# A change to a kernel

A Trainium2 kernel in raw Bass. Each change is traced through the code before it is run; then its result is given, and at the end why.

## The inputs

From the reference program:

~~~python
D_MODEL = 1024
BATCH = 1
SEQ = 128
DEPTH = 4
DEC_BATCH = 1
DEC_SEQ = 128
PAST_LEN = 128
GRID_W = 64
N_MIXERS = 3
N_POOL_LAYERS = (DEPTH + 2) // 3
N_ATTN_LAYERS = (DEPTH + 1) // 3
N_FOURIER_LAYERS = DEPTH // 3
POOL_WINDOWS = (2, 4, 8, 16)
POOL_GROUPS = 4
POOL_CH = D_MODEL // POOL_GROUPS
HEAD_DIM = 64
N_HEADS = D_MODEL // HEAD_DIM
WIN_ROWS = 8
WIN_COLS = 16
FOURIER_GROUPS = 4
N_EXPERTS = 16
N_EXPERT_GROUPS = 4
EXPERTS_PER_GROUP = N_EXPERTS // N_EXPERT_GROUPS
TOP_K = 2
D_EXPERT = 512
EPS = 1e-6
ATTN_SCALE = HEAD_DIM ** -0.5
kernel_name = 'hybrid_pool_natten_fourier_moe_dit_step'
_drawn_inputs = setup_inputs
def setup_inputs(seed: int = 0) -> dict:
    key = jax.random.key(seed)
    kk = jax.random.split(key, 24)
    D = D_MODEL
    def nrm(k, shape, s):
        return jax.random.normal(k, shape, jnp.float32) * s
    return {
        'x_prompt': nrm(kk[0], (BATCH, SEQ, D), 1.0),
        'x_sample': nrm(kk[1], (DEC_BATCH, DEC_SEQ, D), 1.0),
        'cache_k': nrm(kk[2], (DEC_BATCH, N_ATTN_LAYERS, PAST_LEN, N_HEADS, HEAD_DIM), 1.0),
        'cache_v': nrm(kk[3], (DEC_BATCH, N_ATTN_LAYERS, PAST_LEN, N_HEADS, HEAD_DIM), 1.0),
        'c': nrm(kk[4], (DEC_BATCH, D), 1.0),
        'c_ctx': nrm(kk[5], (D,), 1.0),
        'ada_w': nrm(kk[6], (DEPTH, D, 6 * D), 0.5 * D ** -0.5),
        'ada_b': nrm(kk[7], (DEPTH, 6 * D), 0.01),
        'norm1_g': 1.0 + nrm(kk[8], (DEPTH, D), 0.1),
        'norm2_g': 1.0 + nrm(kk[9], (DEPTH, D), 0.1),
        'pool_w': nrm(kk[10], (N_POOL_LAYERS, POOL_GROUPS, POOL_CH, POOL_CH), POOL_CH ** -0.5),
        'pool_scale': 1.0 + nrm(kk[11], (N_POOL_LAYERS, D), 0.1),
        'attn_wqkv': nrm(kk[12], (N_ATTN_LAYERS, D, 3 * D), D ** -0.5),
        'attn_wo': nrm(kk[13], (N_ATTN_LAYERS, D, D), D ** -0.5),
        'attn_rpb': nrm(kk[14], (N_ATTN_LAYERS, N_HEADS, 2 * WIN_ROWS - 1, 2 * WIN_COLS - 1), 0.1),
        'fourier_w': nrm(kk[15], (N_FOURIER_LAYERS, D, D), D ** -0.5),
        'router_w': nrm(kk[16], (D, N_EXPERTS), D ** -0.5),
        'router_b': nrm(kk[17], (N_EXPERTS,), 0.01),
        'moe_w_gate': nrm(kk[18], (DEPTH, N_EXPERTS, D, D_EXPERT), D ** -0.5),
        'moe_w_up': nrm(kk[19], (DEPTH, N_EXPERTS, D, D_EXPERT), D ** -0.5),
        'moe_w_down': nrm(kk[20], (DEPTH, N_EXPERTS, D_EXPERT, D), D_EXPERT ** -0.5),
        'final_norm_g': 1.0 + nrm(kk[21], (D,), 0.1),
    }
def setup_inputs(seed=0):
    import zlib
    import numpy as np
    out = dict(_drawn_inputs(seed))
    spreads = {}
    factors = {}
    for name, (base, spread) in spreads.items():
        noise = np.random.default_rng([zlib.crc32(name.encode()), seed]).standard_normal(out[name].shape)
        drawn = base * np.exp(spread * noise) if base else spread * noise
        out[name] = __import__('jax').numpy.asarray(drawn.astype(out[name].dtype))
    for name, factor in factors.items():
        out[name] = (out[name] * factor).astype(out[name].dtype)
    return out
~~~

## The kernel

This version passes the check below. Parts that the changes do not touch are left out, as marked.

~~~python
from contextlib import ExitStack
import numpy as np
import concourse.bass as bass
from concourse import mybir
F32 = mybir.dt.float32
F32R = mybir.dt.float32r
I32 = mybir.dt.int32
ALU = mybir.AluOpType
ACT = mybir.ActivationFunctionType
AX_X = mybir.AxisListType.X
P = 128
D = 1024
DB = D // P
SEQ = 128
NSEQ = 2
T = NSEQ * SEQ
DEPTH = 4
HEADS = 16
HD = 64
PAIRS = HEADS // 2
E = 16
GROUP = 4
# ... lines 23 to 34 left out
NU = len(UNITS)
# ... lines 36 to 55 left out
PE_ONEHOT_TURN, PE_GATES = 12, 13
ONEHOT_COPIED, GATES_COPIED = 16, 15
NEXT_ONEHOT = 24
PE_GATHER = {NU - 7: [0], NU - 6: [1], NU - 5: [2, 3], NU - 4: [4], NU - 3: [5], NU - 2: [6], NU - 1: [7]}
# ... lines 60 to 65 stand in the diff
ADA_PER = ADA_CHUNKS // NG
ADA_SLOTS = 2
PE_ADA = {7: 0, 15: 1, 22: 2, 28: 3, 34: 4, 40: 5}
PE_ADA_TURN = {11: 0, 18: 1, 25: 2, 31: 3, 37: 4, 43: 5}
# ... lines 70 to 79 left out
def host_constants():
# ... lines 81 to 85 left out
    base[:, C_HALVES:C_HALVES + SLOTS] = (i[:, None] % SLOTS) == np.arange(SLOTS)[None, :]
    base[:, C_IOTA:C_IOTA + P] = (i % SLOTS)[None, :]
    base[:, C_LIMITS:C_LIMITS + 3] = SLOTS * np.arange(1, 4)[None, :]
    j = np.arange(GROUP)
    base[:, C_BEFORE:C_BEFORE + 16] = (j[None, :] < j[:, None]).reshape(1, 16)
    base[:, C_AFTER:C_AFTER + 16] = (j[None, :] > j[:, None]).reshape(1, 16)
    pool = np.zeros((P, 4, P), np.float32)
# ... lines 93 to 99 stand in the diff
    ok = (cq[None, :] >= start[:, None]) & (cq[None, :] < start[:, None] + WIN_COLS)
    attn[:, 0, :] = np.where(ok, 0.0, MASKED)
    attn[i, 1, (i // GRID_W) * GRID_W + GRID_W - 1 - cq] = 1.0
    four = np.zeros((P, 2 * P + 2 * 512), np.float32)
    wn = 2 * np.pi * np.outer(i, i) / SEQ
    four[:, 0:P] = np.cos(wn) / np.sqrt(SEQ)
    four[:, P:2 * P] = -np.sin(wn) / np.sqrt(SEQ)
    c = np.arange(256)
    wc = 2 * np.pi * np.outer(c, c) / 256
    both = np.concatenate([np.cos(wc), np.sin(wc)], axis=1) / 16.0
    four[:, 2 * P:] = both.reshape(2, P, 512).transpose(1, 0, 2).reshape(P, 1024)
    return {"k_base": base, "k_pool": pool.reshape(P, 512), "k_attn": attn.reshape(P, 256), "k_four": four}
def build(nc, x_prompt, x_sample, cache_k, cache_v, c, c_ctx, ada_w, ada_b, norm1_g, norm2_g, pool_w,
# ... lines 113 to 116 left out
    with ctx:
        def sb(name, shape, dt=F32, stack=ctx):
            return stack.enter_context(nc.sbuf_tensor(name, shape, dt))
        def sem(name):
            return ctx.enter_context(nc.semaphore(name))
        xT = sb("xT", [P, DB, T])
        hT = sb("hT", [P, DB, T])
# ... lines 124 to 133 left out
        amul = sb("amul", [P, DB, NSEQ])
        pcoef = sb("pcoef", [P, DB, NSEQ])
        ms = sb("ms", [P, T])
        rstd = sb("rstd", [P, T])
        newton = sb("newton", [P, T])
# ... lines 139 to 148 left out
        before = const[:, C_BEFORE:C_BEFORE + 16]
        after = const[:, C_AFTER:C_AFTER + 16]
# ... lines 151 to 169 left out
        with ExitStack() as mix:
# ... lines 171 to 176 left out
            ckT = sb("ckT", [P, DB, SEQ], F32, mix)
            knew = sb("knew", [P, D], F32, mix)
            bias = sb("bias", [P, HEADS, P], F32, mix)
            oT = sb("oT", [P, DB, T], F32, mix)
            soft = sb("soft", [P, 2, 2, 3 * P], F32, mix)
            pT = sb("pT", [P, 2, 2, 3 * P], F32, mix)
            kattn = sb("kattn", [P, 2, P], F32, mix)
            mstat = sb("mstat", [P, 2, 3, 4], F32, mix)
            rpad = sb("rpad", [HEADS, 3, P], F32, mix)
# ... lines 186 to 194 stand in the diff
            sb("work3", [P, DB, T], F32, mix3)
            sb("wm3", [P, WM_RING, DB, WM_COLS], F32, mix3)
            ftok = sb("ftok", [P, NSEQ, 4, 512], F32, mix3)
            fT = sb("fT", [P, DB, T], F32, mix3)
            kfour = sb("kfour", [P, 2 * P + 1024], F32, mix3)
        with ExitStack() as mix4:
            sb("work4", [P, DB, T], F32, mix4)
# ... lines 202 to 220 left out
        ps = ctx.enter_context(nc.psum_tensor("ps", [P, 8, 512], F32))
        B_G, B_U, B_Y, B_T, B_A, B_M = 0, 1, 2, 4, 5, 7
        bias_dram = nc.dram_tensor("bias_rows", [HEADS, 3, P], F32, kind="Internal").ap()
# ... lines 224 to 228 left out
        s_xq = sem("s_xq")
        s_sq = sem("s_sq")
        s_ss = sem("s_ss")
        s_ms = sem("s_ms")
        s_rt = sem("s_rt")
        s_n1 = sem("s_n1")
        s_n2 = sem("s_n2")
        s_hq = sem("s_hq")
# ... lines 237 to 252 left out
        s_ga = sem("s_ga")
        s_gev = sem("s_gev")
        s_god = sem("s_god")
# ... lines 256 to 270 left out
        s_ada = sem("s_ada")
        s_adac = sem("s_adac")
        s_adat = sem("s_adat")
# ... lines 274 to 281 stand in the diff
        s_qkve = sem("s_qkve")
        s_qkvo = sem("s_qkvo")
        s_bias = sem("s_bias")
        s_pad = sem("s_pad")
        s_flip = sem("s_flip")
        s_biass = sem("s_biass")
# ... lines 288 to 306 left out
        KINDS = [l % 3 for l in range(DEPTH)]
# ... lines 308 to 310 left out
        KC_AFTER = [32, 80, 96, 128]
        def quarter(t, q):
            return t[:, 2 * q:2 * q + 2, :]
        def per_token(v, q):
            return v[:, 2 * q:2 * q + 2, :].unsqueeze(3).to_broadcast([P, 2, NSEQ, SEQ])
        def by_seq(t):
            return t.rearrange("p d (s t) -> p d s t", s=NSEQ)
# ... lines 318 to 321 left out
        def _(sp):
# ... lines 323 to 326 left out
            def load_units(l, e, q):
                kind, _, i = UNITS[2 * q]
                slot = q % RAW
                if kind == "gu":
                    rows = slice(i * P, (i + 2) * P)
                    for n, w in enumerate((moe_w_gate, moe_w_up)):
                        sp.dma_start(raw[:, slot, :, n * F:(n + 1) * F],
                                     w[l, e, rows, :].rearrange("(b p) f -> p b f", p=P)).then_inc(s_raw[slot], 16)
# ... lines 335 to 343 left out
            for l in range(DEPTH):
                def group(k):
                    it = base + k
# ... lines 347 to 353 left out
                    for q in range(PAIR_LOADS):
                        if q in ADA_LOADED:
                            ada_chunk(ADA_LOADED[q])
                        sp.wait_ge(s_lo, it * NU + 2 * q + 2)
# ... lines 358 to 372 left out
        def _(pool):
# ... lines 374 to 393 left out
            for dst, src in loads:
                pool.dma_start(dst, src).then_inc(s_load, 16)
            def weight_tile(name, i):
# ... lines 397 to 399 left out
                src = {"qkv": attn_wqkv, "wo": attn_wo, "four": fourier_w}[name][0]
                pool.dma_start(wm[:, n % WM_RING, :, :],
                               src.rearrange("(b p) n -> p b n", p=P)[:, :, i * WM_COLS:(i + 1) * WM_COLS]
                               ).then_inc(s_wm[n % WM_RING], 16)
            for l in range(DEPTH):
                pool.wait_ge(s_xq, 4 * (2 * l) + 4)
                if KINDS[l] == 0:
                    j = l // 3
                    if l == 0:
# ... lines 409 to 416 stand in the diff
                    pool.dma_start(kattn[:, :, :], k_attn).then_inc(s_kc, 16)
                    pool.dma_start(ck[:, :], cache_k[0, 0].rearrange("m h d -> m (h d)")).then_inc(s_kc, 16)
                    pool.dma_start(cv[:, :], cache_v[0, 0].rearrange("m h d -> m (h d)")).then_inc(s_kc, 16)
                    nc.gpsimd.memset(rpad[:, :, :], 0.0).then_inc(s_pad, 1)
                    pool.wait_ge(s_pad, 1)
                    pool.dma_start(rpad[:, :, 48:79], attn_rpb[0, :, WIN_ROWS - 2:WIN_ROWS + 1, :]).then_inc(s_bias, 16)
                    pool.wait_ge(s_bias, 16)
                    pool.dma_start(bias_dram, rpad[:, :, :]).then_inc(s_bias, 16)
                    pool.wait_ge(s_bias, 32)
                    for r in range(2):
                        for kr in range(2):
                            src = bass.AP(tensor=bias_dram.tensor, offset=(kr - r + 1) * P,
# ... lines 429 to 431 left out
                            pool.dma_start(dst, src).then_inc(s_bias, 16)
# ... lines 433 to 442 left out
                else:
                    pool.dma_start(kfour[:, :], k_four).then_inc(s_kc, 16)
# ... lines 445 to 447 left out
                nc.gpsimd.memset(hT[:, :, :], 0.0).then_inc(s_acc0, 1)
# ... lines 449 to 452 left out
        def _(ac):
            ac.wait_ge(s_vecs, 1)
            nc.scalar.activation(cact[:, :, :], cond.rearrange("p (s b) -> p s b", s=NSEQ), ACT.Silu).then_inc(s_cact, 1)
            def ada_copy(count):
                ac.wait_ge(s_ada, count + 1)
                ac.wait_ge(s_adat, count - (ADA_CHUNKS - 6))
                nc.scalar.activation(ada_row[0:NSEQ, :], ps[0:NSEQ, B_M, T:T + ADA_COLS], ACT.Copy).then_inc(s_adac, 1)
            def copy_first(a, b):
                for chunk in range(a * MOD_CHUNKS, b * MOD_CHUNKS):
                    ac.wait_ge(s_ada, chunk + 1)
                    nc.scalar.activation(ada_rows[:, chunk * ADA_COLS:(chunk + 1) * ADA_COLS],
                                         ps[0:NSEQ, B_M, T:T + ADA_COLS], ACT.Copy).then_inc(s_adac, 1)
            def norm(n):
                for q in range(4):
                    ac.wait_ge(s_xq, 4 * n + q + 1)
                    if n == 0 and q == 0:
                        ac.wait_ge(s_xt, 4)
                    nc.scalar.activation(quarter(work, q), quarter(xT, q), ACT.Square).then_inc(s_sq, 1)
                ac.wait_ge(s_ms, n + 1)
                nc.scalar.activation(rstd[:, :], ms[:, :], ACT.Sqrt).then_inc(s_rt, 1)
            def router(l):
# ... lines 474 to 478 left out
                for b in range(4):
                    ac.wait_ge(s_tok, 4 * l + b + 1)
                    nc.scalar.activation(h_hi[:, b // 2, (b % 2) * 512:(b % 2 + 1) * 512], ps[:, b, :],
                                         ACT.Copy).then_inc(s_thi, 1)
            def mixer_attention():
                for t in range(0, 12, 2):
                    ac.wait_ge(s_wmu, t + 1)
                    bank = ps[:, t % 4, :]
                    if t < 8:
                        dst = quarter(work if t < 4 else kT, t % 4)
                        nc.scalar.activation(dst, bank.rearrange("p (d t) -> p d t", d=2), ACT.Copy).then_inc(s_qkve, 1)
                    else:
                        nc.scalar.activation(vtok[:, :, (t - 8) * 256:(t - 7) * 256],
                                             bank.rearrange("p (s n) -> p s n", s=NSEQ), ACT.Copy).then_inc(s_qkve, 1)
                for b in range(4):
# ... lines 494 to 496 left out
                    nc.scalar.activation(dst, ps[:, 4 + b, :], ACT.Copy).then_inc(s_kts, 1)
                def exps(hp):
                    ac.wait_ge(s_max, hp + 1)
                    for e in range(2):
                        for part, (a, b) in enumerate(((0, P), (P, 3 * P))):
                            v = soft[:, hp % 2, e, a:b]
                            nc.scalar.activation(v, v, ACT.Exp, bias=mstat[:, hp % 2, 1, 2 * e + part:2 * e + part + 1],
                                                 accum_out=mstat[:, hp % 2, 2, 2 * e + part:2 * e + part + 1]
                                                 ).then_inc(s_exp, 1)
                def copy_turned(hp):
                    ac.wait_ge(s_pt2, hp + 1)
                    if hp >= 2:
# ... lines 509 to 518 stand in the diff
                    nc.scalar.activation(ftok[:, b // 4, b % 4, :], ps[:, b, :], ACT.Copy).then_inc(s_f1e, 1)
                for g in range(4):
                    ac.wait_ge(s_f2, g + 1)
                    nc.scalar.activation(quarter(fT, g), ps[:, g, :].rearrange("p (d t) -> p d t", d=2),
                                         ACT.Copy).then_inc(s_f2s, 1)
            base = 0
# ... lines 525 to 531 stand in the diff
                    mixer_fourier()
                norm(2 * l + 1)
                if l == 0:
                    copy_first(4, 5)
# ... lines 536 to 549 stand in the diff
                            ac.wait_ge(s_gcs, it + 1)
                        if e % 2 == 0:
                            ac.wait_ge(s_comb, it8 + (4 * l + 4 + 2 * e))
                    for b in range(2):
                        nc.scalar.activation(y_hi[:, e % 2, b * 512:(b + 1) * 512], ps[:, B_Y + b, :], ACT.Copy,
# ... lines 555 to 561 stand in the diff
                    it = ac.snap(base + k)
                    it8 = ac.snap(it * 8)
                    it48 = ac.snap(it * NU)
                    gi = ac.snap(it + l)
                    following = ac.snap(it + (l + 1))
                    def split_hi(u):
                        slot = (u // 2) % RAW
                        if u % 2 == 0:
                            ac.wait_ge(s_raw[slot], it * (32 * PAIR_LOADS // RAW) + 32 * (u // 2 // RAW + 1))
                        ac.wait_ge(s_unit, it48 + (u + 1))
                        nc.scalar.activation(w_hi[:, u % RING, :], raw[:, slot, u % 2, :], ACT.Copy).then_inc(s_hi, 1)
                    for u in range(NU):
                        split_hi(u)
                        if u in GU_COPIED:
                            e = GU_COPIED[u]
                            ac.wait_ge(s_unit, it48 + (RING + END_GU[e] + 1))
                            ac.wait_ge(s_turn, it * GROUP + e + GRANT)
                            for b in range(2):
                                nc.scalar.activation(gu[:, b * F:(b + 1) * F], ps[:, B_G + b, :], ACT.Copy).then_inc(s_gus, 1)
                        if u == ONEHOT_COPIED:
                            for b in range(2):
                                ac.wait_ge(s_oht, it * 2 + (b + 1))
                                nc.scalar.activation(onehotT[:, 2 * b:2 * b + 2, :], ps[:, B_A + b, :].rearrange(
                                    "p (e t) -> p e t", e=2), ACT.Copy).then_inc(s_ohs, 1)
                        if u in SILU:
                            e = SILU[u]
                            ac.wait_ge(s_turn, it * GROUP + (e + 1) + GRANT)
# ... lines 589 to 595 stand in the diff
                            output_hi(OUTPUT_HI[u], it48, it8, it)
                        if u in GATHERED_EVEN:
                            gathered(following, GATHERED_EVEN[u])
                        if u in ADA_COPIED and l < DEPTH - 1:
                            ada_copy(it * ADA_PER + (ADA_CHUNKS + ADA_COPIED[u]))
                base = ac.snap(base + n * NG)
                gathered(base + l, DB - 2)
                output_hi(3, base * NU, None, None)
            norm(2 * DEPTH)
            for b in range(4):
                ac.wait_ge(s_yt, b + 1)
                nc.scalar.activation(xio[:, b // 2, (b % 2) * 512:(b % 2 + 1) * 512], ps[:, b, :], ACT.Copy).then_inc(s_yts, 1)
        @block.vector
        def _(v):
            links = [0]
            def link(ins):
                links[0] += 1
                ins.then_inc(s_link, 1)
                v.wait_ge(s_link, links[0])
# ... lines 615 to 618 left out
            for q in range(4):
                v.wait_ge(s_xt, q + 1)
                v.tensor_copy(quarter(xT, q), ps[:, q, :].rearrange("p (d t) -> p d t", d=2)).then_inc(s_xq, 1)
            v.wait_ge(s_vecs, 2)
            def store_ada(layer, chunk, count):
# ... lines 624 to 626 left out
                v.tensor_tensor(m.rearrange("p (n s) -> p n s", s=NSEQ),
                                ps[:, B_M, 0:2 * ADA_NB].rearrange("p (n s) -> p n s", s=NSEQ),
                                bb.unsqueeze(2).to_broadcast([P, ADA_NB, NSEQ]), ALU.add).then_inc(s_adas, 1)
            def store_first(a, b):
                for n in range(a, b):
                    v.wait_ge(s_adat, n + 1)
                    v.tensor_tensor(mod(0, n), ps[:, MOD_BANK[n], 0:2 * DB].rearrange("p (n s) -> p n s", s=NSEQ),
                                    adab[:, n * DB:(n + 1) * DB].unsqueeze(2).to_broadcast([P, DB, NSEQ]),
                                    ALU.add).then_inc(s_adas, 1)
                v.wait_ge(s_adas, b)
# ... lines 637 to 665 stand in the diff
                        v.wait_ge(s_n2, 4 * n + q + 1)
                        v.tensor_tensor(h, h, per_token(shift, q), ALU.add).then_inc(s_hq, 1)
            def residual(src, coef, q):
                for d in range(2):
                    for s in range(NSEQ):
                        x = xT[:, 2 * q + d, s * SEQ:(s + 1) * SEQ]
                        ins = v.scalar_tensor_tensor(x, src(d, s), coef[:, 2 * q + d, s:s + 1], x, ALU.mult, ALU.add)
                ins.then_inc(s_xq, 1)
            def residual_from_banks(done, before, coef, first_bank):
                for q in range(4):
                    v.wait_ge(done, before + q + 1)
                    bank = ps[:, first_bank + q, :]
# ... lines 678 to 716 stand in the diff
                    if t < 8:
                        dst = quarter(work if t < 4 else kT, t % 4)
                        v.tensor_copy(dst, bank.rearrange("p (d t) -> p d t", d=2)).then_inc(s_qkvo, 1)
# ... lines 720 to 725 stand in the diff
                    if hp >= 2:
                        v.wait_ge(s_pt2, hp - 1)
                    else:
                        v.wait_ge(s_biass, 4)
                    banks = ps[:, 2 * par:2 * par + 2, 0:3 * P]
                    v.tensor_scalar(soft[:, par, :, 0:P], banks[:, :, 0:P], SCALE, None, ALU.mult)
                    v.tensor_scalar(soft[:, par, :, 2 * P:3 * P], banks[:, :, 2 * P:3 * P], SCALE, None, ALU.mult)
                    link(v.scalar_tensor_tensor(soft[:, par, :, P:2 * P], banks[:, :, P:2 * P], SCALE,
                                                bias[:, 2 * hp:2 * hp + 2, :], ALU.mult, ALU.add))
                    v.tensor_reduce(mstat[:, par, 0, 0:4:2], soft[:, par, :, 0:P], AX_X, ALU.max)
                    link(v.tensor_reduce(mstat[:, par, 0, 1:4:2], soft[:, par, :, P:3 * P], AX_X, ALU.max))
                    v.tensor_scalar(mstat[:, par, 1, :], mstat[:, par, 0, :], -1.0, None, ALU.mult).then_inc(s_max, 1)
                def normalise(hp):
                    par = hp % 2
                    v.wait_ge(s_exp, 4 * hp + 4)
                    link(v.reciprocal(mstat[:, par, 0, :], mstat[:, par, 2, :]))
                    for part, (a, b) in enumerate(((0, P), (P, 3 * P))):
                        r = mstat[:, par, 0, part:4:2].unsqueeze(2).to_broadcast([P, 2, b - a])
                        ins = v.tensor_tensor(soft[:, par, :, a:b], soft[:, par, :, a:b], r, ALU.mult)
                    ins.then_inc(s_prob, 1)
                def copy_output(hp):
# ... lines 747 to 758 stand in the diff
                for b in range(1, 8, 2):
                    v.wait_ge(s_f1, b + 1)
                    v.tensor_copy(ftok[:, b // 4, b % 4, :], ps[:, b, :]).then_inc(s_f1o, 1)
                residual_from_banks(s_wmu, WM_AT[("four", 0)], mod(l, 2), 0)
            def router(l):
                v.wait_ge(s_sig, l + 1)
                sc = r_sc[:, :, :]
                link(v.tensor_tensor(r_sel[:, :, :].rearrange("p (s g) e -> p s (g e)", s=NSEQ), sc,
# ... lines 767 to 769 left out
                for i in range(3):
                    m = 3 - i
                    ins = v.tensor_tensor(r_pair[:, :, at:at + m], sel[:, :, i:i + 1].to_broadcast([P, NSEQ * NG, m]),
# ... lines 773 to 793 left out
                mask = r_mask[:, :, :]
                v.tensor_tensor(mask.rearrange("p s (g e) -> p (s g) e", e=GROUP), r_rank[:, :, :],
                                best.unsqueeze(2).to_broadcast([P, NSEQ * NG, GROUP]), ALU.mult).then_inc(s_mask, 1)
# ... lines 797 to 803 left out
                for b in range(4):
                    v.wait_ge(s_thi, 4 * l + b + 1)
                    piece = (slice(None), b // 2, slice((b % 2) * 512, (b % 2 + 1) * 512))
                    v.tensor_tensor(h_lo[piece], ps[:, b, :], h_hi[piece].bitcast(F32), ALU.subtract).then_inc(s_tlo, 1)
# ... lines 808 to 819 left out
                v.tensor_scalar(rounds[:, l:l + 1], r_cnt[:, 4:5], 1.0, None, ALU.add).then_inc(s_rounds, 1)
                v.wait_ge(s_rounds, l + 1)
            base = 0
            for l in range(DEPTH):
# ... lines 824 to 829 left out
                def onehots(group, g):
                    pos = posx[:, :, :, :].rearrange("p k s e -> p (k s e)")[:, bass.ds(group * 8, 8)]
                    v.tensor_tensor(onehot[:, :, :, :].rearrange("p s e c -> p (s e) c"),
                                    iota.unsqueeze(1).to_broadcast([P, 8, P]),
# ... lines 834 to 843 stand in the diff
                        piece = (slice(None), e % 2, slice(b * 512, (b + 1) * 512))
                        v.scalar_tensor_tensor(y_lo[piece], ps[:, B_Y + b, :], gcol[:, e:e + 1],
                                               y_hi[piece].bitcast(F32), ALU.mult, ALU.subtract).then_inc(s_ylo, 1)
                def add_up(q, count):
                    v.wait_ge(s_comb, count)
                    h = quarter(hT, q)
                    v.tensor_tensor(h, h, ps[:, B_A + q % 2, :].rearrange("p (d t) -> p d t", d=2),
                                    ALU.add).then_inc(s_acc, 1)
                v.wait_ge(s_posx, 2)
# ... lines 853 to 859 stand in the diff
                    it = v.snap(base + k)
                    it8 = v.snap(it * 8)
                    it48 = v.snap(it * NU)
# ... lines 863 to 865 left out
                    gi = v.snap(it + l)
                    following = v.snap(it + (l + 1))
                    def split_lo(u):
                        v.wait_ge(s_hi, it48 + (u + 1))
                        v.tensor_tensor(w_lo[:, u % RING, :], raw[:, (u // 2) % RAW, u % 2, :],
                                        w_hi[:, u % RING, :].bitcast(F32), ALU.subtract).then_inc(s_lo, 1)
                    for u in range(NU):
# ... lines 873 to 875 left out
                        if u == GATES_COPIED:
                            v.wait_ge(s_gc, it + 1)
                            v.tensor_copy(gcol[:, :], ps[:, B_Y, 0:GROUP]).then_inc(s_gcs, 1)
                        if u in HIDDEN:
                            e = HIDDEN[u]
                            v.wait_ge(s_silu, it * GROUP + (e + 1))
                            v.tensor_tensor(act[:, :], sg[:, :], ps[:, B_T, FB * SLOTS:2 * FB * SLOTS],
                                            ALU.mult).then_inc(s_prod, 1)
                            v.wait_ge(s_prod, it * GROUP + (e + 1) + GRANT)
                            v.wait_ge(s_unit, it48 + (RING + (END_DN[e - 1] + 1 if e else 0)))
                            a3 = act[:, :].rearrange("p (b s) -> p b s", b=FB)
                            v.tensor_copy(a_hl[:, :, 0:SLOTS], a3).then_inc(s_ahi, 1)
                            v.wait_ge(s_ahi, it * GROUP + (e + 1))
                            v.tensor_tensor(a_hl[:, :, SLOTS:2 * SLOTS], a3, a_hl[:, :, 0:SLOTS].bitcast(F32),
                                            ALU.subtract).then_inc(s_alo, 1)
# ... lines 891 to 916 left out
        def _(pe):
# ... lines 918 to 958 left out
            def router(l):
                n = 2 * l + 1
                for s in range(NSEQ):
                    for b in range(DB):
                        if s == 0 and b % 2 == 0:
                            pe.wait_ge(s_hq, 4 * n + b // 2 + 1)
# ... lines 965 to 967 left out
                for b in range(4):
                    s, half = b // 2, b % 2
# ... lines 970 to 981 left out
                pe.matmul(ps[:, B_M, 2 * E:3 * E], ones, r_mask[:, 1, :], start=False, stop=True).then_inc(s_pos, 1)
            def mixer_pool(l):
                if l == 0:
# ... lines 985 to 1005 stand in the diff
                        pe.wait_ge(s_hq, 4 * (2 * l) + 4)
                    pe.wait_ge(s_wm[n % WM_RING], 16 * (n // WM_RING + 1))
                    if t >= 4:
# ... lines 1009 to 1012 left out
                    for d in range(2):
                        for b in range(DB):
                            if t < 8:
                                lhs, rhs = wm[:, n % WM_RING, b, d * P:(d + 1) * P], hT[:, b, :]
                            else:
# ... lines 1018 to 1023 stand in the diff
                        j = 4 * (b % 2) + i
                        src = ck[:, j * P:(j + 1) * P] if b < 2 else kT[:, j, 0:SEQ]
                        if b == 2 and i == 0:
                            pe.wait_ge(s_qkve, 4)
                            pe.wait_ge(s_qkvo, 4)
                        mm = pe.transpose(ps[:, 4 + b, i * P:(i + 1) * P], src, ident)
# ... lines 1030 to 1033 left out
                def scores(hp):
                    if hp >= 2:
                        pe.wait_ge(s_max, hp - 1)
                    for e in range(2):
                        rows = slice(e * HD, (e + 1) * HD)
                        bank = ps[:, 2 * (hp % 2) + e, :]
# ... lines 1040 to 1071 left out
                pe.wait_ge(s_os, PAIRS)
# ... lines 1073 to 1082 left out
            def mixer_fourier(l):
                pe.wait_ge(s_kc, KC_AFTER[l])
                chan = kfour[:, 2 * P:].rearrange("p (b n) -> p b n", b=2)
                for b8 in range(8):
                    s, g = b8 // 4, b8 % 4
                    pe.wait_ge(s_hq, 4 * (2 * l) + g + 1)
# ... lines 1089 to 1105 left out
            for l in range(DEPTH):
# ... lines 1107 to 1112 left out
                (mixer_pool, mixer_attention, mixer_fourier)[KINDS[l]](l)
# ... lines 1114 to 1116 left out
                    pe.wait_ge(s_adac, 4 * MOD_CHUNKS)
                norm(2 * l + 1)
                pe.wait_ge(s_ms, 2 * l + 2)
                if l == 0:
# ... lines 1121 to 1132 stand in the diff
                def combine(pair, q):
                    for d in range(2):
                        n2 = 0
                        for e in range(2):
                            for y in (y_hi, y_lo):
                                mm = pe.matmul(ps[:, B_A + q % 2, d * T:(d + 1) * T],
# ... lines 1139 to 1142 left out
                def combine_last(q, it8, gi):
                    if q == 0:
                        pe.wait_ge(s_ylo, it8 + (2 * l + 2 + GRANT))
                    if q < 2:
                        pe.wait_ge(s_god if q else s_gev, gi * 4 + 4)
                    else:
                        pe.wait_ge(s_acc, it8 + (4 * l + q - 1 + GRANT))
                    combine(1, q)
                pe.wait_ge(s_rounds, l + 1)
                pe.wait_ge(s_tlo, 4 * l + 4)
# ... lines 1153 to 1159 stand in the diff
                    it = pe.snap(base + k)
                    it4 = pe.snap(it * 4)
                    it8 = pe.snap(it * 8)
                    it48 = pe.snap(it * NU)
                    gi = pe.snap(it + l)
                    following = pe.snap(it + (l + 1))
                    def gate_up_unit(e, b):
                        u = FIRST[("gu", e)] + b
                        if e == 0:
                            pe.wait_ge(s_god if b % 2 else s_gev, gi * 4 + (b // 2 + 1))
                        if b == 0:
                            pe.wait_ge(s_gus, it8 + 2 * e + GRANT)
                        pe.wait_ge(s_lo, it48 + (u + 1 + RAW_CREDIT))
# ... lines 1173 to 1177 left out
                    def down_unit(e, b):
                        u = FIRST[("dn", e)] + b
                        if b == 0:
                            pe.wait_ge(s_alo, it4 + (e + 1))
                            pe.wait_ge(s_ylo, it8 + (2 * l + 2 + 2 * e + GRANT))
                            if e == 0:
                                pe.wait_ge(s_gcs, it + 1)
                        pe.wait_ge(s_lo, it48 + (u + 1 + RAW_CREDIT))
# ... lines 1186 to 1190 left out
                    def turn(e):
                        pe.wait_ge(s_gus, it8 + (2 * e + 2) + GRANT)
# ... lines 1193 to 1197 left out
                    def turn_onehots():
                        pe.wait_ge(s_acc, it8 + (4 * l + 4 + GRANT))
# ... lines 1200 to 1249 left out
            for b in range(4):
                s, half = b // 2, b % 2
# ... lines 1252 to 1279 left out
~~~

## The check

Each version is built for the chip and then run in the instruction-level simulator with its race detector on. The run must end, and the outputs must be finite and agree with the reference within bounds. A version can fail by a data race, a semaphore race, a deadlock, NaN or inf, wrong values, a read of memory that it has not written, or a refusal by the build. The simulator fills memory that was never written with NaN and refuses most reads of bytes that still belong to an earlier tile. The race detector takes semaphore waits and drains, with what follows from them, as order. Queue order serves between TensorE's matmuls and transposes, except in the row-tile case below; on another engine it does not order a compute instruction's write after an earlier compute instruction's read, whatever the distance. It also counts as data races, when nothing orders them, two engines on one PSUM bank and 32-partition quadrant, reads included; two matmuls from different row tiles of one tiling mode into one bank and quadrant; and two Pool instructions in which different Q7 cores both read or both write the same 16 partitions, the cores being counted from each operand's start partition. A wait on an engine's compute instruction covers its earlier compute instructions. Most reads of SBUF or PSUM bytes last written under another tensor's name are refused, padding included.

## Change 1, to the kernel above

~~~diff
--- before.py
+++ after.py
@@ -60,6 +60,7 @@
 GATHERED_EVEN = {NU - 4: 0, NU - 2: 2, NU - 1: 4}
 GATHERED_ODD = {NU - 4: 1, NU - 2: 3, NU - 1: 5}
 LAST_EVEN, LAST_ODD = 1, 0
+FIRST_GATHER_BANKS = [2, 3, 5, 6, 4, 7, 5, 6]
 ADA_COLS = 256
 ADA_NB = ADA_COLS // P
 ADA_CHUNKS = 6 * D // ADA_COLS
@@ -93,7 +94,8 @@
     for g, win in enumerate((2, 4, 8, 16)):
         lo = np.clip(i - win // 2, 0, SEQ)
         hi = np.clip(i - win // 2 + win, 0, SEQ)
-        pool[:, g, :] = (1.0 / (hi - lo))[None, :]
+        inside = (i[:, None] >= lo[None, :]) & (i[:, None] < hi[None, :])
+        pool[:, g, :] = inside / (hi - lo)[None, :] - np.eye(P)
     attn = np.zeros((P, 2, P), np.float32)
     cq = i % GRID_W
     start = np.clip(cq - WIN_COLS // 2, 0, GRID_W - WIN_COLS)
@@ -186,9 +188,7 @@
         with ExitStack() as mix2:
             work2 = sb("work2", [P, DB, T], F32, mix2)
             ada_rows = sb("ada_rows", [NSEQ, 6 * D], F32, mix2)
-            zpad = sb("zpad", [P, DB, NSEQ, 144], F32, mix2)
-            wsum = sb("wsum", [P, DB, NSEQ, 144], F32, mix2)
-            poolT = sb("poolT", [P, DB, T], F32, mix2)
+            ztok = sb("ztok", [P, 4, NSEQ, 256], F32, mix2)
             kpool = sb("kpool", [P, 4, P], F32, mix2)
             wp = sb("wp", [P, 4, 2, 256], F32, mix2)
         with ExitStack() as mix3:
@@ -274,8 +274,9 @@
         s_posx = sem("s_posx")
         s_adas = sem("s_adas")
         s_kc = sem("s_kc")
-        s_pz = sem("s_pz")
-        s_pt = sem("s_pt")
+        s_z = sem("s_z")
+        s_ze = sem("s_ze")
+        s_zo = sem("s_zo")
         s_mix = sem("s_mix")
         s_wm = [sem(f"s_wm{k}") for k in range(WM_RING)]
         s_wmu = sem("s_wmu")
@@ -409,8 +410,6 @@
                         pool.wait_ge(s_vecs, 2)
                     pool.dma_start(kpool[:, :, :], k_pool).then_inc(s_kc, 16)
                     pool.dma_start(wp[:, :, :, :], pool_w[j].rearrange("g (b p) d -> p g b d", p=P)).then_inc(s_kc, 16)
-                    nc.gpsimd.memset(zpad[:, :, :, 0:8], 0.0).then_inc(s_pz, 1)
-                    nc.gpsimd.memset(zpad[:, :, :, 136:144], 0.0).then_inc(s_pz, 1)
                 elif KINDS[l] == 1:
                     for i in range(3):
                         weight_tile("qkv", i)
@@ -509,10 +508,17 @@
                         ac.wait_ge(s_o, hp - 1)
                     nc.scalar.activation(pT[:, hp % 2, :, :], ps[:, 4:6, 0:3 * P], ACT.Copy).then_inc(s_pts, 1)
                 exps(0)
+                exps(1)
                 for hp in range(PAIRS):
-                    if hp + 1 < PAIRS:
-                        exps(hp + 1)
                     copy_turned(hp)
+                    if hp + 2 < PAIRS:
+                        exps(hp + 2)
+            def mixer_pool(l):
+                j = l // 3
+                for g in range(0, 4, 2):
+                    ac.wait_ge(s_z, 4 * j + g + 1)
+                    nc.scalar.activation(ztok[:, g, :, :].rearrange("p s n -> p (s n)"), ps[:, g, :],
+                                         ACT.Copy).then_inc(s_ze, 1)
             def mixer_fourier():
                 for b in range(0, 8, 2):
                     ac.wait_ge(s_f1, b + 1)
@@ -525,7 +531,11 @@
             for l in range(DEPTH):
                 norm(2 * l)
                 if l == 0:
-                    copy_first(0, 4)
+                    copy_first(0, 3)
+                if KINDS[l] == 0:
+                    mixer_pool(l)
+                if l == 0:
+                    copy_first(3, 4)
                 if KINDS[l] == 1:
                     mixer_attention()
                 if KINDS[l] == 2:
@@ -536,14 +546,17 @@
                 router(l)
                 if l == 0:
                     copy_first(5, 6)
-                def gathered(gi, db):
+                def gathered(gi, db, bank=None):
                     ac.wait_ge(s_ga, gi * 8 + (db + 1))
                     nc.scalar.activation(
                         xg[:, db, :, :].rearrange("p e (h s) -> p h e s", h=2),
-                        ps[:, B_A, :].rearrange("p (h e s) -> p h e s", h=2, e=GROUP), ACT.Copy).then_inc(s_gev, 1)
-                def output_hi(e, it48, it8, it):
+                        ps[:, B_A if bank is None else bank, :].rearrange("p (h e s) -> p h e s", h=2, e=GROUP),
+                        ACT.Copy).then_inc(s_gev, 1)
+                def output_hi(e, it48, it8, it, gi=None):
                     if e == 3:
                         ac.wait_ge(s_unit, it48 + RING)
+                        if it is not None:
+                            ac.wait_ge(s_god, gi * 4 + 1)
                     else:
                         ac.wait_ge(s_unit, it48 + (RING + END_DN[e] + 1))
                         if e == 0:
@@ -555,7 +568,7 @@
                                              scale=gcol[:, e:e + 1]).then_inc(s_yhi, 1)
                 first = ac.snap(base + l)
                 for db in range(0, DB - 2, 2):
-                    gathered(first, db)
+                    gathered(first, db, FIRST_GATHER_BANKS[db])
                 ac.wait_ge(s_rounds, l + 1)
                 n = ac.value_load(rounds[0:1, l:l + 1], min_val=1, max_val=MAX_ROUNDS)
                 with ac.Fori(0, n * NG) as k:
@@ -589,7 +602,7 @@
                             ac.wait_ge(s_prod, it * GROUP + e + GRANT)
                             nc.scalar.activation(sg[:, :], ps[:, B_T, 0:FB * SLOTS], ACT.Silu).then_inc(s_silu, 1)
                         if u == LAST_HI:
-                            output_hi(3, it48, it8, it)
+                            output_hi(3, it48, it8, it, gi)
                         if u == LAST_EVEN:
                             gathered(gi, DB - 2)
                         if u in OUTPUT_HI:
@@ -637,29 +650,42 @@
             v.memset(posx[:, MAX_ROUNDS * NG, :, :], -1.0).then_inc(s_posx, 1)
             v.memset(ada_row[:, :], 0.0).then_inc(s_posx, 1)
             def norm(n, gain, scale, shift, stores=None):
+                g2 = gain.unsqueeze(2).to_broadcast([P, DB, NSEQ])
+                def gain_and_scale():
+                    if scale is None:
+                        link(v.tensor_copy(amul[:, :, :], g2))
+                    else:
+                        link(v.scalar_tensor_tensor(amul[:, :, :], scale, 1.0, g2, ALU.add, ALU.mult))
+                def times_gain(q, src, done):
+                    v.tensor_tensor(by_seq(quarter(hT, q)), by_seq(quarter(src, q)), per_token(amul, q),
+                                    ALU.mult).then_inc(done, 1)
+                def times_rstd(q, src, done):
+                    v.tensor_tensor(quarter(hT, q), quarter(src, q), rstd[:, :].unsqueeze(1).to_broadcast([P, 2, T]),
+                                    ALU.mult).then_inc(done, 1)
+                if stores is None:
+                    gain_and_scale()
+                    for q in range(4):
+                        v.wait_ge(s_xq, 4 * n + q + 1)
+                        times_gain(q, xT, s_n1)
                 v.wait_ge(s_ss, n + 1)
                 v.tensor_scalar(ms[:, :], ps[:, B_M, 0:T], 1.0 / D, EPS, ALU.mult, ALU.add).then_inc(s_ms, 1)
                 v.wait_ge(s_rt, n + 1)
                 link(v.reciprocal(rstd[:, :], rstd[:, :]))
-                link(v.tensor_tensor(newton[:, :], rstd[:, :], rstd[:, :], ALU.mult))
+                link(v.scalar_tensor_tensor(newton[:, :], rstd[:, :], -0.5, rstd[:, :], ALU.mult, ALU.mult))
                 link(v.tensor_tensor(newton[:, :], newton[:, :], ms[:, :], ALU.mult))
-                link(v.tensor_scalar(newton[:, :], newton[:, :], -0.5, 1.5, ALU.mult, ALU.add))
-                link(v.tensor_tensor(rstd[:, :], rstd[:, :], newton[:, :], ALU.mult))
-                r2 = rstd[:, :].unsqueeze(1).to_broadcast([P, 2, T])
-                for q in range(4):
-                    v.tensor_tensor(quarter(hT, q), quarter(xT, q), r2, ALU.mult).then_inc(s_n1, 1)
+                link(v.scalar_tensor_tensor(rstd[:, :], newton[:, :], 1.5, rstd[:, :], ALU.add, ALU.mult))
                 if stores is not None:
+                    for q in range(4):
+                        times_rstd(q, xT, s_n1)
                     store_first(*stores)
-                g2 = gain.unsqueeze(2).to_broadcast([P, DB, NSEQ])
-                if scale is None:
-                    link(v.tensor_copy(amul[:, :, :], g2))
-                else:
-                    link(v.scalar_tensor_tensor(amul[:, :, :], scale, 1.0, g2, ALU.add, ALU.mult))
+                    gain_and_scale()
                 last = s_hq if shift is None else s_n2
                 for q in range(4):
-                    h = by_seq(quarter(hT, q))
                     v.wait_ge(s_n1, 4 * n + q + 1)
-                    v.tensor_tensor(h, h, per_token(amul, q), ALU.mult).then_inc(last, 1)
+                    if stores is None:
+                        times_rstd(q, hT, last)
+                    else:
+                        times_gain(q, hT, last)
                 if shift is not None:
                     for q in range(4):
                         h = by_seq(quarter(hT, q))
@@ -678,39 +704,15 @@
                     residual(lambda d, s: bank[:, (2 * d + s) * SEQ:(2 * d + s + 1) * SEQ], coef, q)
             def mixer_pool(l):
                 j = l // 3
-                v.wait_ge(s_pz, 2 * j + 2)
-                for q in range(4):
-                    v.wait_ge(s_hq, 4 * (2 * l) + q + 1)
-                    link(v.tensor_copy(zpad[:, 2 * q:2 * q + 2, :, 8:136], by_seq(quarter(hT, q))))
-                v.wait_ge(s_kc, KC_AFTER[l])
-                link(v.tensor_tensor(wsum[:, :, :, 0:143], zpad[:, :, :, 0:143], zpad[:, :, :, 1:144], ALU.add))
-                width, n = 2, 143
-                sums, spare = wsum, zpad
-                for g in range(4):
-                    out = by_seq(quarter(poolT, g))
-                    a = 8 - width // 2
-                    inv = kpool[:, g, :].unsqueeze(1).unsqueeze(1).to_broadcast([P, 2, NSEQ, SEQ])
-                    link(v.tensor_tensor(out, sums[:, 2 * g:2 * g + 2, :, a:a + SEQ], inv, ALU.mult))
-                    v.tensor_tensor(out, out, by_seq(quarter(hT, g)), ALU.subtract).then_inc(s_pt, 1)
-                    if g < 3:
-                        n -= width
-                        rest = slice(2 * g + 2, DB)
-                        link(v.tensor_tensor(spare[:, rest, :, 0:n], sums[:, rest, :, 0:n],
-                                             sums[:, rest, :, width:width + n], ALU.add))
-                        sums, spare = spare, sums
-                        width *= 2
+                for g in range(1, 4, 2):
+                    v.wait_ge(s_z, 4 * j + g + 1)
+                    v.tensor_copy(ztok[:, g, :, :].rearrange("p s n -> p (s n)"), ps[:, g, :]).then_inc(s_zo, 1)
                 if l == 0:
                     store_first(2, 3)
                 gain = pscale[:, j * DB:(j + 1) * DB].unsqueeze(2).to_broadcast([P, DB, NSEQ])
                 link(v.tensor_tensor(pcoef[:, :, :], mod(l, 2), gain, ALU.mult))
                 residual_from_banks(s_mix, 4 * j, pcoef, 0)
             def mixer_attention(l):
-                v.wait_ge(s_kc, KC_AFTER[l])
-                mask = kattn[:, 0, :].unsqueeze(1).to_broadcast([P, 4, P])
-                for b in range(4):
-                    v.wait_ge(s_flip, b + 1)
-                    v.tensor_tensor(bias[:, 4 * b:4 * b + 4, :], ps[:, 4 + b, :].rearrange("p (h k) -> p h k", h=4),
-                                    mask, ALU.add).then_inc(s_biass, 1)
                 for t in range(1, 12, 2):
                     v.wait_ge(s_wmu, t + 1)
                     bank = ps[:, t % 4, :]
@@ -720,6 +722,12 @@
                     else:
                         v.tensor_copy(vtok[:, :, (t - 8) * 256:(t - 7) * 256],
                                       bank.rearrange("p (s n) -> p s n", s=NSEQ)).then_inc(s_qkvo, 1)
+                v.wait_ge(s_kc, KC_AFTER[l])
+                mask = kattn[:, 0, :].unsqueeze(1).to_broadcast([P, 4, P])
+                for b in range(4):
+                    v.wait_ge(s_flip, b + 1)
+                    v.tensor_tensor(bias[:, 4 * b:4 * b + 4, :], ps[:, 4 + b, :].rearrange("p (h k) -> p h k", h=4),
+                                    mask, ALU.add).then_inc(s_biass, 1)
                 def scale_bias_max(hp):
                     par = hp % 2
                     v.wait_ge(s_sc, hp + 1)
@@ -747,12 +755,13 @@
                     v.wait_ge(s_o, hp + 1)
                     v.tensor_copy(oT[:, hp, :], ps[:, 6 + hp % 2, 0:T]).then_inc(s_os, 1)
                 scale_bias_max(0)
+                scale_bias_max(1)
                 for hp in range(PAIRS):
-                    if hp + 1 < PAIRS:
-                        scale_bias_max(hp + 1)
                     normalise(hp)
                     if hp >= 1:
                         copy_output(hp - 1)
+                    if hp + 2 < PAIRS:
+                        scale_bias_max(hp + 2)
                 copy_output(PAIRS - 1)
                 residual_from_banks(s_wmu, WM_AT[("wo", 0)], mod(l, 2), 0)
             def mixer_fourier(l):
@@ -834,10 +843,11 @@
                                     pos.unsqueeze(2).to_broadcast([P, 8, P]), ALU.is_equal).then_inc(s_oh, 1)
                     v.tensor_copy(gsel[:, :, :].rearrange("p s e -> p (s e)"),
                                   gx[:, :, :, :].rearrange("p g s e -> p (g s e)")[:, bass.ds(g * 8, 8)]).then_inc(s_oh, 1)
-                def gathered(gi, db):
+                def gathered(gi, db, bank=None):
                     v.wait_ge(s_ga, gi * 8 + (db + 1))
                     v.tensor_copy(xg[:, db, :, :].rearrange("p e (h s) -> p h e s", h=2),
-                                  ps[:, B_A + 1, :].rearrange("p (h e s) -> p h e s", h=2, e=GROUP)).then_inc(s_god, 1)
+                                  ps[:, B_A + 1 if bank is None else bank, :].rearrange(
+                                      "p (h e s) -> p h e s", h=2, e=GROUP)).then_inc(s_god, 1)
                 def output_lo(e, count):
                     for b in range(2):
                         v.wait_ge(s_yhi, count + (b + 1))
@@ -853,7 +863,7 @@
                 onehots(0, 0)
                 first = v.snap(base + l)
                 for db in range(1, DB - 2, 2):
-                    gathered(first, db)
+                    gathered(first, db, FIRST_GATHER_BANKS[db])
                 n = v.value_load(rounds[0:1, l:l + 1], min_val=1, max_val=MAX_ROUNDS)
                 v.wait_ge(s_acc0, 4 * (l + 1))
                 with v.Fori(0, n * NG) as k:
@@ -985,21 +995,22 @@
                     pe.wait_ge(s_ms, 1)
                     ada_first(0, 3)
                 pe.wait_ge(s_kc, KC_AFTER[l])
+                j = l // 3
                 for g in range(4):
-                    pe.wait_ge(s_pt, 4 * (l // 3) + g + 1)
+                    pe.wait_ge(s_hq, 4 * (2 * l) + g + 1)
+                    for s in range(NSEQ):
+                        for b in range(2):
+                            mm = pe.matmul(ps[:, g, s * T:(s + 1) * T], hT[:, 2 * g + b, s * SEQ:(s + 1) * SEQ],
+                                           wp[:, g, b, :], start=(b == 0), stop=(b == 1))
+                    mm.then_inc(s_z, 1)
+                for g in range(4):
+                    pe.wait_ge(s_zo if g % 2 else s_ze, 2 * j + g // 2 + 1)
                     for d in range(2):
-                        for b in range(2):
-                            mm = pe.matmul(ps[:, g, d * T:(d + 1) * T], wp[:, g, b, d * P:(d + 1) * P],
-                                           poolT[:, 2 * g + b, :], start=(b == 0), stop=(b == 1))
+                        for s in range(NSEQ):
+                            mm = pe.matmul(ps[:, g, (2 * d + s) * SEQ:(2 * d + s + 1) * SEQ],
+                                           ztok[:, g, s, d * P:(d + 1) * P], kpool[:, g, :], start=True, stop=True)
                     mm.then_inc(s_mix, 1)
             def mixer_attention(l):
-                pe.wait_ge(s_kc, KC_AFTER[l])
-                pe.wait_ge(s_ms, 2 * l + 1)
-                pe.wait_ge(s_bias, 16 * 6)
-                rows = oT[:, :, :].rearrange("p d t -> p (d t)")
-                for b in range(4):
-                    pe.matmul(ps[:, 4 + b, :], kattn[:, 1, :], rows[:, b * 512:(b + 1) * 512],
-                              start=True, stop=True).then_inc(s_flip, 1)
                 for t in range(12):
                     n = WM_AT[("qkv", t)]
                     if t == 0:
@@ -1018,6 +1029,13 @@
                                 lhs, rhs = hT[:, b, d * SEQ:(d + 1) * SEQ], wm[:, n % WM_RING, b, :]
                             mm = pe.matmul(ps[:, t % 4, d * T:(d + 1) * T], lhs, rhs, start=(b == 0), stop=(b == DB - 1))
                     mm.then_inc(s_wmu, 1)
+                pe.wait_ge(s_kc, KC_AFTER[l])
+                pe.wait_ge(s_ms, 2 * l + 1)
+                pe.wait_ge(s_bias, 16 * 6)
+                rows = oT[:, :, :].rearrange("p d t -> p (d t)")
+                for b in range(4):
+                    pe.matmul(ps[:, 4 + b, :], kattn[:, 1, :], rows[:, b * 512:(b + 1) * 512],
+                              start=True, stop=True).then_inc(s_flip, 1)
                 pe.wait_ge(s_biass, 4)
                 for b in range(4):
                     for i in range(4):
@@ -1121,12 +1139,14 @@
                     ada_first(4, 5)
                     pe.wait_ge(s_adac, 5 * MOD_CHUNKS)
                 router(l)
-                def gather(gi, db):
-                    if db >= 2:
+                def gather(gi, db, bank=None):
+                    if bank is None and db >= 2:
                         pe.wait_ge(s_god if db % 2 else s_gev, gi * 4 + db // 2)
+                    elif db >= 6:
+                        pe.wait_ge(s_god if db % 2 == 0 else s_gev, gi * 4 + (db - 4))
                     for half, h in enumerate((h_hi, h_lo)):
                         for s in range(NSEQ):
-                            mm = pe.matmul(ps[:, B_A + db % 2, half * 256:(half + 1) * 256],
+                            mm = pe.matmul(ps[:, B_A + db % 2 if bank is None else bank, half * 256:(half + 1) * 256],
                                            h[:, s, db * P:(db + 1) * P], onehot[:, s, :, 0:SLOTS],
                                            start=(s == 0), stop=(s == NSEQ - 1))
                     mm.then_inc(s_ga, 1)
@@ -1153,7 +1173,7 @@
                 first = pe.snap(base + l)
                 pe.wait_ge(s_oh, first * 2 + 2)
                 for db in range(DB):
-                    gather(first, db)
+                    gather(first, db, FIRST_GATHER_BANKS[db])
                 n = pe.value_load(rounds[0:1, l:l + 1], min_val=1, max_val=MAX_ROUNDS)
                 pe.wait_ge(s_acc0, 4 * (l + 1))
                 with pe.Fori(0, n * NG) as k:
~~~

### Trace

1. The hunks, in order.
- `FIRST_GATHER_BANKS = [2, 3, 5, 6, 4, 7, 5, 6]`: PSUM banks for the gathers ahead of the loop.
- `k_pool`: now a 128x128 averaging matrix minus the identity, per group.
- `mix2`: `zpad`, `wsum`, `poolT` go; `ztok` comes.
- Semaphores: `s_pz`, `s_pt` go; `s_z`, `s_ze`, `s_zo` come. Pool memsets removed.
- ACT: `exps` runs two pairs ahead; `mixer_pool` copies groups 0, 2; `copy_first(0, 4)` is split.
- ACT `gathered` takes a bank; `output_hi(3, ...)` waits on `s_god`.
- DVE `norm`: the gain goes onto `hT` before rstd; Newton is fused.
- DVE pool and attention: groups 1, 3 copied; bias adds after the qkv copies; `scale_bias_max` two ahead.
- DVE `gathered` takes a bank.
- PE: pool as two matmul passes over banks 0-3; flips after qkv; `gather` takes a bank and a new wait.

2. Pool matrix. `inside[i, t]` is true for lo[t] <= i < hi[t] and is divided by the column count. The second matmul contracts over token, `ztok[:, g, s, d*P:(d+1)*P]` against `kpool[:, g, :]`, giving [channel, t]. The first gives [token, 256] from `hT` and `wp[:, g, b, :]`. Weighting and averaging act on different axes, so the swap keeps the product. `-np.eye(P)` carries the old `ALU.subtract`. Output columns `(2*d+s)*SEQ` match `residual_from_banks`.

3. Pool order. Does the second pass overwrite bank g while it is still being read? j=0: g=0 waits `s_ze` 1, g=1 `s_zo` 1, g=2 `s_ze` 2, g=3 `s_zo` 2. These are exactly the copies of groups 0..3, and each bank has one reader. At layer 3, j=1 gives 3, 3, 4, 4, and the readers wait `s_z` 5..8. Each half of a bank is a closed start/stop group before the next one starts, so clearing the written bits loses nothing. `ztok` is fully written, 512 columns per group, before it is read. Closed.

4. Split `copy_first`. ACT takes chunks of 0..2, then the pool copies, then 3. PE runs `ada_first(0, 3)` before the pool matmuls and waits for 4*MOD_CHUNKS only after the mixer. Where `ada_first(3, 4)` stands is left out; nothing printed puts it ahead of the pool.

5. Norm. Fused Newton: newton = -0.5 r r, times ms, then (newton + 1.5) r, which is the old formula. Is `hT` overwritten early? With `stores is None`, `times_gain` waits `s_xq` 4n+q+1. That increment sits on the DVE residual of quarter q, which itself waited on PE's last mixer or combine work, or read `hT` itself. `times_rstd(q, hT, last)` waits `s_n1` 4n+q+1. In the `stores` branch the roles are swapped, with the same count. `amul` is rewritten only after `s_n1` or `s_n2` of the earlier norm was waited on. `rstd` by ACT waits `s_ms`, which follows the old reads on DVE. Closed on the printed lines.

6. Attention. Flips write banks 4-7, qkv uses `t % 4`. PE keeps `s_ms` 2l+1 before bank 7, and `s_biass` 4 precedes the transposes into banks 4-7. The bias rows live in the `oT` bytes, which `copy_output` writes only after the flips. No qkv copy waits for the flips or the bias adds on either side.
Two ahead: DVE runs max 0, max 1, normalise 0, max 2, normalise 1, output 0, max 3. Max 2 reuses slot 0 and waits `s_pt2` 1, which is after the transposes of pair 0 and so after `s_prob` 1, whose instruction also reads `mstat[:, 0, 0]`. ACT runs exps 0, 1, turned 0, exps 2; exps 2 waits `s_max` 3, and max 2 needs scores(2), which asks only `s_max` 1. PE's full order is left out, but no printed wait closes a cycle. The last trips, hp=6 and 7, issue no further max.

7. First gathers. db to bank: 0:2, 1:3, 2:5, 3:6, 4:4, 5:7, 6:5, 7:6. Are banks 0-3 free of the router's readers? `s_tlo` 4l+4 covers the DVE subtracts, which waited on `s_thi`, so banks 2 and 3 are free. Bank 7: `s_oh` first*2+2 comes after DVE's router reads. The lines ordering `copy_first(5, 6)` against it are left out.

8. Reuse in the first gathers. Bank 5 is written by db 2 and again by db 6; bank 6 by db 3 and again by db 7. Readers: ACT takes even db, `gathered(first, db, FIRST_GATHER_BANKS[db])`, incrementing `s_gev`: db 0 gives 4gi+1, db 2 4gi+2, db 4 4gi+3. DVE takes odd db: db 1 gives `s_god` 4gi+1, db 3 4gi+2, db 5 4gi+3.
The new wait: `elif db >= 6: pe.wait_ge(s_god if db % 2 == 0 else s_gev, gi * 4 + (db - 4))`. For db 6 it is `s_god` >= 4gi+2, the DVE copy of db 3 out of bank 6. For db 7 it is `s_gev` >= 4gi+3, the ACT copy of db 4.
db 7 into bank 6: its reader, DVE's db 3 copy, was already waited on at db 6. Ordered.
db 6 into bank 5: its reader is ACT's db 2 copy, `s_gev` 4gi+2. The wait does not name it.

9. Is that read ordered by another route? DVE's db 3 copy waited on `s_ga` 8gi+4, a PE count, and so knows nothing of ACT's copies of these gathers. PE between db 2 and db 6 has no wait: db 3, 4 and 5 match neither branch, since a bank is given and db < 6. `s_oh` and `s_tlo` came before db 0. The `s_gev` wait of db 7 comes after db 6's matmuls. So ACT's read of bank 5 (db 2) and PE's `start=True` write of bank 5 (db 6) are unordered. The Trainium skill's PSUM page states that TensorE writing and ScalarE reading one bank and quadrant at once collide. Here the bytes are also the same 512 columns on all 128 partitions. The gap exists in layer 0 already, for gi = 0: `s_god` >= 2.

10. The remaining bank uses. Loop unit b=4 of expert 0 waits `s_gev` 4gi+3 before bank 4 is used, and b=5 waits `s_god` 4gi+3, ahead of PE_ADA at unit 7 in bank 7. `output_hi(3)` on ACT reads banks 2 and 3 on the first trip; the added `s_god` 4gi+1 separates it from DVE's read of bank 3, and ACT read bank 2 itself. The loop's db 6 and 7 copies read `B_A` = 5 and `B_A + 1` = 6, matching the table. No stuck wait: ACT and DVE copy db 0..5 without needing db 6.

11. Weighing. The pool rewrite, norm and attention close on the printed waits, and nothing printed points to a build refusal or a deadlock. The missing order on bank 5 is certain in the code on every schedule: `gather(first, 6, 5)` waits for the DVE count while ACT holds the bank. Even where timing lets ACT finish first, a detector that takes waits and drains, not timing, as order sees two unordered accesses. The forecast is a data race between PE's db 6 gather and ACT's db 2 copy, in layer 0.

Verdict before the run: it fails with a data race (chance of passing: 5 in 100).

### Result

The version failed with a data race.

~~~text
PsumBankConflict: PSUM bank conflict (core 0): PE WRITE(ps) and the earlier Activation READ(ps) both use PSUM bank 5, partitions 0-31, and nothing orders them: the earlier instruction is Activation instruction #44 and engine PE is only synchronized with Activation instructions through #42.
Prior Instruction I-2756 : ACT Activation wait:S[s_ga]>=3 out=[dt.float32r@xg_set+1024:[[4096, 128], [64, 2], [128, 4], [1, 64]]] in=[dt.float32@ps_set+2560:[[4096, 128], [1, 512]], 0, 1, 0] func=ActivationFunctionType.Copy  update:S[s_gev]++1
Current Instruction I-8072 :  PE Matmult wait:S[s_god]>=2 out=[dt.float32@ps_set+2560:[[4096, 128], [1, 256]]] in=[dt.float32r@onehot_set:[[1024, 128], [128, 4], [1, 64]], dt.float32r@h_hi_set+768:[[2048, 128], [1, 128]]] start_tensor_calc=True stop_tensor_calc=False tile_size=(128, 128) tile_position=(0, 0) 
~~~

## Trying a fix

Steps 8 and 9 found this fault. The prior instruction is ACT's copy of db 2 out of bank 5, which waited `s_ga` 3; the current one is PE's db 6 matmul into bank 5, which waited only `s_god` 2, DVE's count. The two semaphores in the new `elif` wait must change places.

~~~diff
--- before.py
+++ after.py
@@ -1144,5 +1144,5 @@
                         pe.wait_ge(s_god if db % 2 else s_gev, gi * 4 + db // 2)
                     elif db >= 6:
-                        pe.wait_ge(s_god if db % 2 == 0 else s_gev, gi * 4 + (db - 4))
+                        pe.wait_ge(s_god if db % 2 else s_gev, gi * 4 + (db - 4))
                     for half, h in enumerate((h_hi, h_lo)):
                         for s in range(NSEQ):
~~~

db 6 now waits `s_gev` 4gi+2, which is ACT's db 2 copy from bank 5. db 7 waits `s_god` 4gi+3, which also covers DVE's db 3 copy from bank 6. Both counts come from copies made ahead of db 6, so no cycle forms. Bank 4 stays guarded by the `s_gev` 4gi+3 wait of the loop. The remaining risk is a second fault in the loop, attention or layer 3 that this early stop hid. Chance of passing: 82 in 100.

The patched version passed the check.

The run confirms the `s_gev` 4gi+2 wait for db 6 and found no second fault; the patched version was not run on a chip. The patch cures the fault and keeps the whole change. For db 7 it asks `s_god` 4gi+3, one count more than bank 6 needs (4gi+2), so db 7 also waits for the copy of db 5 out of bank 7; that overlap is given up. The copy of db 5 need not be made ahead of db 6, as the fix had it; it needs only a gather issued ahead of db 6, which is why no cycle forms. The pool, norm and attention hunks were not tested alone.

## Why change 1 failed

The deciding rule stands in the check and in the Trainium skill's PSUM page: a TensorE write and a ScalarE read of one bank and quadrant need order. PE also overwrites the bytes being copied. Before the change the `db >= 2` branch protected these lines: db 6 waited `s_gev` 4gi+3, the copy of db 4, then the previous reader of bank 5. A chip is exposed to a collision or a wrong `xg`; whether its timing meets it is not run.

The trace in hindsight. Steps 8 and 9 decided it, and both hold. The message bears them out for gi = 0; the count of 2 on `s_gev` for the copy of db 2 is not printed there and follows from the code. Step 8's finding that db 7 was already covered through db 6's wait also holds by the code. Steps 4, 6 and 7 rested partly on left-out lines: the place of `ada_first(3, 4)`, PE's full attention order, and the readers of bank 7. The patched version contains the rewritten pool, norm and attention unchanged, so it settles those doubts for the simulator.

To carry over. When a fixed bank table replaces an alternating pair of PSUM banks, take each reused bank, find the engine and count of the copy that empties it, and check that the second write is ordered after that copy: by a wait on that semaphore for at least that value, at the write or earlier on the writing engine, or by a chain of waits that leads back to the copy.
